# Column roll: the last 512 rows go through SBUF as whole rows, and the head tiles become a nine-deep ring

A Trainium2 kernel in Tile, reviewed for correctness before it was run.

## The reference

~~~python
import numpy as np
def setup_inputs():
    return {
        "x": np.random.randn(8192, 8192).astype(np.float32),
        "shift": 100,
    }
def reference(x: np.ndarray, shift: int) -> np.ndarray:
    return np.roll(x, shift, axis=1)
import numpy as _np_drawn
_drawn = setup_inputs
def setup_inputs():
    _np_drawn.random.seed(242627970)
    return _drawn()
~~~

## The kernel before

This version passed the check below.

~~~python
from contextlib import ExitStack
import concourse.bass as bass
import concourse.tile as tile
from concourse import bass_utils, mybir
from concourse._compat import with_exitstack
@with_exitstack
def tile_roll_kernel(
    ctx: ExitStack,
    tc: tile.TileContext,
    x: bass.AP,
    shift: int,
    out: bass.AP,
):
    nc = tc.nc
    n_rows, n_cols = x.shape
    s = shift % n_cols
    a = -(-s // 128) * 128
    if 0 < a <= 384 and a + 128 <= n_cols:
        a += 128
    g = a - s
    P = nc.NUM_PARTITIONS
    engines = [nc.sync, nc.scalar]
    n_chunks = 16
    rows = n_rows // n_chunks
    xm = x.rearrange("(c e j) w -> c j e w", e=16, j=4)
    om = out.rearrange("(c e j) w -> c j e w", e=16, j=4)
    if a < n_cols:
        blocks = n_rows // 64
        mid = (a + n_cols) // 256 * 128
        for c in range(blocks):
            parts = ((a, mid), (mid, n_cols)) if c >= blocks - 4 and a < mid else ((a, n_cols),)
            for j in range(4):
                for lo, hi in parts:
                    engines[j % 2].dma_start(out=om[c, j, :, lo:hi], in_=xm[c, j, :, lo - s:hi - s])
    if a == 0:
        return
    if a > 512:
        for i in range(n_chunks):
            r = slice(i * rows, (i + 1) * rows)
            nc.gpsimd.dma_start(out=out[r, :s], in_=x[r, n_cols - s:])
            if g > 0:
                nc.gpsimd.dma_start(out=out[r, s:a], in_=x[r, :g])
        return
    Q = 4
    n_st = n_rows // (P * Q)
    reads = ctx.enter_context(tc.tile_pool(name="reads", bufs=n_st))
    heads = ctx.enter_context(tc.tile_pool(name="heads", bufs=n_st))
    xt = x.rearrange("(k p q) c -> k p q c", q=Q, p=P)
    ot = out.rearrange("(k p q) c -> k p q c", q=Q, p=P)
    tiles = []
    for k in range(n_st):
        t = reads.tile([P, Q - 1, a], x.dtype)
        h = heads.tile([P, Q, a], x.dtype)
        lead = bass.AP(tensor=x.tensor, offset=(k * P * Q + 1) * n_cols - s,
                       ap=[[Q * n_cols, P], [n_cols, Q - 1], [1, a]])
        nc.gpsimd.dma_start(out=t[:], in_=lead, single_packet=True)
        nc.gpsimd.dma_start(out=h[:, Q - 1, :s], in_=xt[k, :, Q - 1, n_cols - s:], single_packet=True)
        nc.vector.tensor_copy(h[:, :Q - 1, :s], t[:, :, :s])
        if g > 0:
            nc.gpsimd.dma_start(out=h[:, 0, s:], in_=xt[k, :, 0, :g], single_packet=True)
            nc.vector.tensor_copy(h[:, 1:, s:], t[:, :, s:])
        tiles.append(h)
    for k, h in enumerate(tiles):
        nc.gpsimd.dma_start(out=ot[k, :, :, :a], in_=h[:], single_packet=True)
_INS = ['x', 'shift']
_OUTS = [((8192, 8192), 'float32')]
_NUMBERS = {'shift': 100}
def kernel(**inputs):
    import numpy as _np
    import concourse.bacc as _bacc
    import concourse.tile as _tile
    from concourse import mybir as _mybir
    from concourse.bass_utils import run_bass_kernel_spmd as _run
    nc = _bacc.Bacc("TRN2", target_bir_lowering=False, num_devices=1)
    arrays, args = {}, []
    for name in _INS:
        if name in _NUMBERS:
            args.append(_NUMBERS[name])
            continue
        a = _np.ascontiguousarray(inputs[name])
        if a.dtype.kind in "iu":
            a = a.astype(_np.int64)
        arrays[f"in_{name}_dram"] = a
        args.append(nc.dram_tensor(f"in_{name}_dram", a.shape, _mybir.dt.from_np(a.dtype), kind="ExternalInput").ap())
    for i, (shape, dtype) in enumerate(_OUTS):
        dt = _mybir.dt.from_np(_np.dtype(dtype))
        args.append(nc.dram_tensor(f"out_{i}_dram", shape, dt, kind="ExternalOutput").ap())
    with _tile.TileContext(nc) as tc:
        tile_roll_kernel(tc, *args)
    r = _run(nc, [arrays], core_ids=[0])
    got = tuple(r.results[0][f"out_{i}_dram"] for i in range(len(_OUTS)))
    return got[0]
~~~

## The change

The kernel rolls an 8192 x 8192 float32 matrix right by 100 columns. The change takes the last 512 rows off the DRAM-to-DRAM path: each group of 128 rows is loaded into SBUF already rotated, by two DMAs, and stored as one contiguous block. To make room for four 32 KiB-per-partition row tiles, the `reads` and `heads` pools shrink from one slot per supertile to nine. The head stores move into the load loop, so each slot is stored before a later supertile takes it.

~~~diff
--- before.py
+++ after.py
@@ -23,10 +23,11 @@
     n_chunks = 16
     rows = n_rows // n_chunks
     xm = x.rearrange("(c e j) w -> c j e w", e=16, j=4)
     om = out.rearrange("(c e j) w -> c j e w", e=16, j=4)
+    through = 512 if 0 < a <= 512 and n_rows > 512 and n_cols <= 8192 else 0
     if a < n_cols:
-        blocks = n_rows // 64
+        blocks = (n_rows - through) // 64
         mid = (a + n_cols) // 256 * 128
         for c in range(blocks):
             parts = ((a, mid), (mid, n_cols)) if c >= blocks - 4 and a < mid else ((a, n_cols),)
             for j in range(4):
@@ -41,11 +42,21 @@
             if g > 0:
                 nc.gpsimd.dma_start(out=out[r, s:a], in_=x[r, :g])
         return
     Q = 4
-    n_st = n_rows // (P * Q)
-    reads = ctx.enter_context(tc.tile_pool(name="reads", bufs=n_st))
-    heads = ctx.enter_context(tc.tile_pool(name="heads", bufs=n_st))
+    n_st = (n_rows - through) // (P * Q)
+    depth = min(n_st, 9 if through else n_st)
+    reads = ctx.enter_context(tc.tile_pool(name="reads", bufs=depth))
+    heads = ctx.enter_context(tc.tile_pool(name="heads", bufs=depth))
+    whole = []
+    if through:
+        rows_in = ctx.enter_context(tc.tile_pool(name="rows_in", bufs=through // P))
+        for i in range(through // P):
+            r = slice(n_rows - through + i * P, n_rows - through + (i + 1) * P)
+            w = rows_in.tile([P, n_cols], x.dtype)
+            nc.gpsimd.dma_start(out=w[:, s:], in_=x[r, :n_cols - s])
+            nc.gpsimd.dma_start(out=w[:, :s], in_=x[r, n_cols - s:])
+            whole.append((r, w))
     xt = x.rearrange("(k p q) c -> k p q c", q=Q, p=P)
     ot = out.rearrange("(k p q) c -> k p q c", q=Q, p=P)
     tiles = []
     for k in range(n_st):
@@ -59,10 +70,15 @@
         if g > 0:
             nc.gpsimd.dma_start(out=h[:, 0, s:], in_=xt[k, :, 0, :g], single_packet=True)
             nc.vector.tensor_copy(h[:, 1:, s:], t[:, :, s:])
         tiles.append(h)
-    for k, h in enumerate(tiles):
-        nc.gpsimd.dma_start(out=ot[k, :, :, :a], in_=h[:], single_packet=True)
+        if k == depth - 1:
+            for r, w in whole:
+                nc.gpsimd.dma_start(out=out[r, :], in_=w[:])
+        if k >= depth - 1:
+            nc.gpsimd.dma_start(out=ot[k - depth + 1, :, :, :a], in_=tiles[k - depth + 1][:], single_packet=True)
+    for k in range(n_st - depth + 1, n_st):
+        nc.gpsimd.dma_start(out=ot[k, :, :, :a], in_=tiles[k][:], single_packet=True)
 _INS = ['x', 'shift']
 _OUTS = [((8192, 8192), 'float32')]
 _NUMBERS = {'shift': 100}
 def kernel(**inputs):
~~~

## The check

The check is the build for the chip, then a run in the instruction-level simulator with its race detector on. The run must end, and the outputs must be finite and agree with the reference within bounds. The ways it can end:

A. it passes
B. a data race: two accesses to the same memory (SBUF, PSUM or DRAM) that nothing orders
C. a semaphore race: a wait that different increments can meet, or an increment or clear that is not ordered with a wait and can change what the wait sees
D. deadlock or hang: instructions wait on each other for ever, whether the build finds the cycle, the simulator stops, or the run times out
E. NaN or inf turns up in an output or on the way
F. wrong values: finite, but they differ from the reference by more than the check allows
G. a read of memory that was never written or still holds another tile's data, or an access out of bounds
H. the build refuses the kernel: no space, an operand or instruction that the hardware rules do not allow, or a check of the builder such as low-precision accumulation
I. the chip stops the program with an error

## The review, before the run

**Numbers for this input.** `s = 100`. `a` is first 128, then 256 after the bump, and `g = 156`. `through = 512`, since `0 < 256 <= 512`, `n_rows > 512` and `n_cols <= 8192`. `blocks = 7680 // 64 = 120`, `n_st = 15`, `depth = 9`.

**SBUF space (first risk).** Per partition, `rows_in` holds 4 x 32768 = 131072 bytes, `reads` 9 x 3072 = 27648 and `heads` 9 x 4096 = 36864. The sum is 195584 bytes. The Trainium skill's SBUF page gives about 208 KiB (212992 bytes) usable on trn2 after the descriptor scratch. Rounding each `reads` slot up to 4096 bytes would still give only 204800. It fits.

**Slot reuse in `heads`.** Supertiles 0 to 8 take the nine slots. At `k == 8` the code emits the store of `tiles[0]` through `if k >= depth - 1`, before the first write of `h` for `k = 9`. In general the tile of trip k needs the slot of tile k - 9, and that tile's store is emitted in trip k - 1. Every release therefore precedes its demand in program order, so no slot cycle exists. The in-loop stores cover tiles 0 to 6 (k = 8 to 14). The tail `range(n_st - depth + 1, n_st)` covers 7 to 14. Each of the 15 is stored exactly once.

**Slot reuse in `reads`.** `t` of trip k is last read by that trip's two `tensor_copy` calls, so the slot needed at trip k + 9 depends only on earlier Vector work. No deadlock.

**Ordering on a reused `heads` slot.** The slot of the tile for `k = 9` is written by two gpsimd DMAs and two Vector copies into different regions. All must wait for the store of `tiles[0]` to finish reading. Tile tracks the release against all accessors of the old tile and generates the waits. The Vector copies do not depend on the gpsimd DMA that writes `h` first, so they need their own wait on the release. This is the place that deserves the least trust, because the earlier version never reused a slot. It is still ordinary pool rotation with several writers, with no manual semaphore and no access outside Tile's view.

**Queue order.** On gpsimd the order in the code is row loads, head loads 0 to 8, four row stores, then alternating head store and loads. Each wait is on an earlier DMA or on a Vector copy fed by earlier DMAs. Nothing waits on later work.

**Uninitialised or stale reads.** `w[:, s:]` and `w[:, :s]` together cover all 8192 columns before `in_=w[:]`. `t` is written whole. `h` is covered by `[:, :3, :s]`, `[:, 3, :s]`, `[:, 0, s:]` and `[:, 1:, s:]`. A reused slot is fully rewritten before its store.

**DRAM overlap.** The sync and scalar copies write rows 0 to 7679, columns 256 and up; c stops at 119. The head stores write rows 0 to 7679, columns 0 to 255. `out[r, :]` writes rows 7680 to 8191, all columns. The sets are disjoint and cover the output. `x` is only read.

**Values.** `w[:, s:] = x[r, :n_cols - s]` and `w[:, :s] = x[r, n_cols - s:]` are `np.roll` by 100. The `lead` pattern starts at the tail of row 4p + q and runs 156 elements into the next row; with k at most 14 it stays in bounds. Everything is a float32 copy, so there is no rounding.

**DMA shapes.** The new DMAs have 128 partitions and rows of 32368, 400 or 32768 bytes. At one descriptor per row that is 128 descriptors per side, and no dtype changes. The gpsimd queue already carried larger descriptor counts (384 and 512 runs), and the other queues already carry runs of 31744 bytes.

**Pool lifetimes.** All three pools are entered on the same `ctx`, close in reverse order, and stay open past the last store.

Chances: A 0.91, B 0.02, C 0.01, D 0.02, E 0.003, F 0.007, G 0.01, H 0.018, I 0.002.

Forecast: A

## The result

The version passed the check. It also gave the right result on a Trainium2 chip.

## Which parts matter

Each of these was run through the same check:

- the change without its part at lines 63 to 64 (from `for k, h in enumerate(tiles):`) of the kernel before: produced NaN or inf ("output 0 (8192, 8192): relative error nan (under 2e-2 is asked for); farthest at (7680, 0): nan for 1.4012397527694702; 4194304 of 67108864 elements are not finite")

## Why

**Space.** Each partition holds four row tiles (4 x 32768 = 131072 bytes), nine `reads` slots (27648) and nine `heads` slots (36864), 195584 bytes in all. The Trainium skill's "SBUF — State Buffer" page gives about 208 KiB usable (212992 bytes). The cap `depth = min(n_st, 9 if through else n_st)` makes it fit. With all 15 slots per pool the sum is 238592 bytes, above even the 224 KiB of active memory. That variant was not run.

**The row tiles.** `w[:, s:]` and `w[:, :s]` together fill 8192 columns, and `in_=w[:]` reads all of them. The store sits under `if k == depth - 1`, which is true once, at k = 8. It is the only writer of rows 7680 to 8191, because `blocks = (n_rows - through) // 64` and `n_st = (n_rows - through) // (P * Q)` take those rows from the other two paths.

The run with a part left out confirms this. Without the last hunk, the old store loop remains and `whole` is loaded but never stored. The report has 4194304 elements not finite, which is 512 x 8192, and names (7680, 0). That is exactly the size of the block that loses its only writer.

**Reuse of head slots.** Fifteen supertiles rotate through nine slots. The tile of trip k takes the slot of tile k - 9, whose store is emitted in trip k - 1. The loop stores tiles 0 to 6, and `range(n_st - depth + 1, n_st)` stores 7 to 14. A tail that started one later would leave tile 7 unstored, so rows 3584 to 4095 would stay unwritten in columns 0 to 255 (not run).

A reused slot has four writers: two gpsimd DMAs and two Vector copies. All must wait for the old tile's store to finish reading. Tile supplies those waits, since the release of a tile depends on all its accessors. The new tile is then filled whole by `[:, :3, :s]`, `[:, 3, :s]`, `[:, 0, s:]` and `[:, 1:, s:]`.

**What moving the stores did not decide.** The reduced version kept nine slots for 15 tiles, with every head store after the whole load loop. It still built and ran to the end, with no deadlock reported. This fits the rule that the scheduler may take other ready work first: the store of an early tile is ready while a later tile waits for its slot. Emitting the stores inside the loop gave an order that built and passed here, but that run shows it is not needed for a build without a slot cycle. Its effect on speed is not shown.

**Values.** Everything is a float32 copy. `w[:, s:]` takes `x[r, :n_cols - s]` and `w[:, :s]` takes the last 100 columns, which is the roll. In `lead`, each run holds the last 100 elements of one row and the first 156 of the next. The two copies place these in the same row and in the row after.

**Not settled.** The reduced run says only that the other 7680 rows were finite, not that they agreed. The bounds of the `depth` cap were not tried. Other shapes are also open: with `n_rows` from 513 to 1023, `n_st` and `depth` come out as 0, so the loop that holds the row stores would have no trips, and the `(k p q)` rearrange needs whole groups of 512 rows in any case (not run).

## On a chip

This version also gave the right result on a Trainium2 chip, so the pass was borne out for this input. The Trainium skill's "DMA: Bandwidth & Descriptors" page says that two DMAs on one queue are not ordered by the queue, and that only the full completion count shows that data has landed. The new slot reuse therefore rests on the waits Tile generates; how many chip runs were made, and how timing varied between them, is not shown.

## The review in hindsight

The forecast was right. The deciding steps were the SBUF sum of 195584 bytes, the count that each of the 15 head tiles is stored exactly once, and the check that the three write sets in DRAM are disjoint and cover the output.

One argument was stronger than needed. "Every release therefore precedes its demand in program order, so no slot cycle exists" is sound here, but the reduced run had all head stores after the loop with the same nine slots and still built and finished. Program order was a sound argument here, but it is not the line between a build and a deadlock. The place named as least trusted, the reused `heads` slot with several writers, held.

## What to carry to other kernels

When part of an output moves to a new path, list the writers of every region again: shrinking the old paths and loading the new tiles is not enough if the one store is missing, and a non-finite count of exactly rows times columns points at such a region. When a pool is cut below the number of tiles, add up the bytes of all pools and count that each tile is still stored once over the loop and its tail. Stores that come after a loop needing more tiles than slots are not by themselves proof of a deadlock under Tile, since ready work may be scheduled earlier.
